# A change to a kernel

A Trainium2 kernel in raw Bass. Each change is traced through the code before it is run; then its result is given, and at the end why.

## The inputs

From the reference program:

~~~python
D_MODEL = 1024
BATCH = 1
SEQ = 512
DEPTH = 1
RMS_EPS = 1e-6
NEG_INF = -1e30
S5_WIDTH = D_MODEL // 2
S5_GROUP = 16
S5_GROUPS = S5_WIDTH // S5_GROUP
S5_STATE = 64
N_Q_HEADS = 16
N_KV_HEADS = 4
HEAD_DIM = 64
Q_PER_KV = N_Q_HEADS // N_KV_HEADS
WINDOW = 128
ATTN_BLOCK = 128
N_BUCKETS = 32
MAX_DISTANCE = 128
PEER_HEADS = 8
PEER_KEY_DIM = 128
N_SUB_KEYS = 128
N_EXPERTS = N_SUB_KEYS * N_SUB_KEYS
PEER_TOPK = 16
PEER_TOKEN_BLOCK = 128
Q_WIDTH = N_Q_HEADS * HEAD_DIM
KV_WIDTH = N_KV_HEADS * HEAD_DIM
GATE_WIDTH = 2 * D_MODEL
IN_WIDTH = S5_WIDTH + Q_WIDTH + 2 * KV_WIDTH + GATE_WIDTH
DEPTH_2 = 2
A_HEADS = 4
A_QK_DIM = 64
A_V_DIM = 2 * A_QK_DIM
B_Q_HEADS = 8
B_KV_HEADS = 2
B_HEAD_DIM = 64
BAND_BLOCK = 128
C_HEADS = 4
C_Q_RANK = 384
C_KV_RANK = 256
C_NOPE_DIM = 128
C_ROPE_DIM = 64
C_V_DIM = 128
ROPE_THETA = 10000.0
Q_BLOCK = 128
MIX_WIDTH = 512
N_BRANCH = 3
D_FF = 2816
EPS = 1e-6
NEG_INF_2 = -1e30
A_QK_COLS = A_HEADS * 2 * A_QK_DIM
def setup_inputs(seed=0):
    out = dict(first_inputs(seed))
    for name, value in second_inputs(seed + 1).items():
        if name != "x":
            out[name + "_2"] = value
    return out
def setup_inputs(seed=0):
    import zlib
    import numpy as np
    out = dict(_drawn_inputs(seed))
    spreads = {}
    factors = {'ln1_g': 7.16,
     'b_gate': 8.0,
     's5_lambda_re': 8.0,
     's5_log_step': 2.674,
     's5_b_re': 3.605,
     's5_b_im': 3.636,
     's5_c_re': 3.603,
     's5_c_im': 3.57,
     'q_norm_g': 8.0,
     'k_norm_g': 8.0,
     'rel_bias_table': 5.329,
     'attn_sinks': 8.0,
     'ln2_g': 8.0,
     'peer_w_query': 2.982,
     'peer_sub_keys': 2.987,
     'peer_u': 3.305,
     'peer_v': 2.954,
     'b_gate_2': 8.0,
     'b_sinks_2': 25.291,
     'c_q_norm_2': 8.0,
     'c_kv_norm_2': 8.0,
     'a_subln_2': 4.993,
     'ffn2_norm_2': 4.389}
    for name, (base, spread) in spreads.items():
        noise = np.random.default_rng([zlib.crc32(name.encode()), seed]).standard_normal(out[name].shape)
        drawn = base * np.exp(spread * noise) if base else spread * noise
        out[name] = __import__('jax').numpy.asarray(drawn.astype(out[name].dtype))
    for name, factor in factors.items():
        out[name] = (out[name] * factor).astype(out[name].dtype)
    return out
~~~

## The kernel

This version passes the check below. Parts that the changes do not touch are left out, as marked.

~~~python
from contextlib import ExitStack
import numpy as np
import concourse.bass as bass
from concourse import mybir
F32 = mybir.dt.float32
F32R = mybir.dt.float32r
U32 = mybir.dt.uint32
ALU = mybir.AluOpType
ACT = mybir.ActivationFunctionType
AX = mybir.AxisListType
P = 128
T = 512
D = 1024
KD = D // P
# ... lines 15 to 18 left out
S5_TILES = 16
S5_CH = 4
S5_GROUPS = 2 * S5_TILES
LAG = 8
STEPS = T // LAG
HEADS1, KV1 = 16, 4
PEER_H, TOPK, SUBK = 8, 16, 128
PICKS = PEER_H * TOPK
FF = 22
AH, BH = 4, 8
C_SCALE = 192.0 ** -0.5
# ... lines 30 to 47 left out
    "in_c": [[(0, 4), (4, 8)]] * 2 + whole(4, 8), "uq": whole(8, 3), "ukv": whole(4, 2), "uv": [[(0, 8)], [], [], []], "gate_c": whole(8, 8), "br_c": whole(8, 4),
    "out": whole(8, 8), "up2": FFN_UP, "down2": FFN_DOWN,
}
# ... lines 51 to 57 stand in the diff
        self.first = []
        self.loads = []
        for j, parts in enumerate(chunks):
            if j % share:
                self.first.append(self.first[-1])
# ... lines 63 to 76 left out
AT_1, TILES_1, CHUNKS_1 = places(STAGES_1, 0)
# ... lines 78 to 88 left out
        self.sem, self.before, self.per = sem, before, per
    def at(self, n, l, extra=0):
        if l is None:
            return n + extra
        if l is END:
            return self.before + DEPTH * self.per + n + extra
        return l * self.per + (self.before + n) + extra
# ... lines 96 to 99 left out
def build(nc, d):
    ctx = ExitStack()
    with ctx:
        base = (nc.sbuf_base + 511) // 512 * 512
        top = [base]
        def at(name, shape, dt, offset):
            return nc.alloc_sbuf_tensor_at(name, shape, dt, offset=offset)
# ... lines 107 to 127 left out
        late = top[0]
        dist_a = sb("dist_a", [P, 7 * P])
        rel_b = sb("rel_b", [P, 3 * P])
        rope_c = sb("rope_c", [P, T])
        rope_s = sb("rope_s", [P, T])
# ... lines 133 to 146 stand in the diff
            def __init__(self, start):
                self.o = start
            def __call__(self, name, shape, dt=F32):
# ... lines 150 to 180 left out
        s5_z = at("s5_z", [P, 2, S5_TILES, STEPS], F32, place(0))
# ... lines 182 to 190 left out
        grow_a = at("grow_a", [P, S5_TILES, 4 * 16], F32, place(12))
        grow_b = at("grow_b", [P, S5_TILES, 4 * 16], F32, place(14))
        to_state = at("to_state", [P, 2, S5_TILES, P], F32, place(8))
# ... lines 194 to 197 left out
        c_pow = at("c_pow", [P, 2, S5_TILES, LAG, 16], F32, place(16))
# ... lines 199 to 201 left out
        c_re = at("c_re", [P, S5_TILES, 32], F32, place(32))
        assert place(33) <= limit
        c_neg = rstd[:].rearrange("p (t c) -> p t c", c=32)
        d_col = at("d_col", [P, S5_GROUPS], F32, late + 2048)
        powers = at("powers", [P, 2, 3, S5_TILES], F32, late + 2048 + 4 * S5_GROUPS)
        a = Area(mark)
        sgh = a("sgh", [P, S5_CH, T], F32R)
        sgl = a("sgl", [P, S5_CH, T], F32R)
        gate1 = a("gate1", [P, KD, T])
        gate_s = at("gate_s", [P, KD, T], F32, base)
# ... lines 212 to 219 stand in the diff
        at_l = at("at_l", [P, 4, T], F32R, mark + 4 * T * 2)
        work1 = at("work1", [P, 2, T], F32, mark + 4 * T * 6)
        mixl1 = at("mixl1", [P, KD, T], F32R, mark + 4 * T * 8)
# ... lines 223 to 261 left out
        row_use = [row_of[:n + 1].count(r) for n, r in enumerate(row_of)]
        row_last = [max([m for m in range(n) if row_of[m] == r], default=None) for n, r in enumerate(row_of)]
        RAW_FREE = 1 + row_of.index("raw")
        ROWS_W_FREE = 1 + max(n for n, r in enumerate(row_of) if r[0] == "w" and r != "work")
        psum = ctx.enter_context(nc.psum_tensor("bank", [P, 8 * T], F32))
        bank = [psum[:, i * T:(i + 1) * T] for i in range(8)]
# ... lines 268 to 274 stand in the diff
            return Signal(ctx.enter_context(nc.semaphore(name)), before, per)
        def sem(name):
            return ctx.enter_context(nc.semaphore(name))
# ... lines 278 to 320 left out
        bias_in = sem("bias_in")
        stored = sem("stored")
        made = sem("made")
# ... lines 324 to 329 stand in the diff
        s5_powers = sem("s5_powers")
        s5_turned = sem("s5_turned")
        s5_copied = sem("s5_copied")
# ... lines 333 to 338 left out
        s5_c_powers = sem("s5_c_powers")
# ... lines 340 to 342 left out
        s5_y_in = [sem(f"s5_y_in{j}") for j in range(S5_CH)]
# ... lines 344 to 365 left out
        def whole_at(at_, j, l, extra=0):
            if at_.share > 1:
                return product.sem, product.at(done(at_.tile0, l) + j + 1, l, extra)
            return product.sem, product.at(done(at_.tile0 + at_.first[j] + len(at_.chunks[j]), l), l, extra)
# ... lines 370 to 411 left out
        def s5v(name):
            return s5c[:, S5_NAMES.index(name), :]
# ... lines 414 to 418 left out
        def _(sp):
            sp.dma_start(c1[:], d["cols1"]).then_inc(c1_loaded, 16)
            for n in range(2):
                half = slice(n * KD // 2, (n + 1) * KD // 2)
# ... lines 423 to 458 left out
            with sp.Fori(0, DEPTH) as l:
                def base_row(name, r):
                    return l * (total_rows[name] * P) + r * P
                def stage_l(stage, source):
                    a_ = AT_L[stage]
# ... lines 464 to 468 left out
                def ffn(up, down):
                    a_, r = AT_L[up], per["w8_l"]
# ... lines 471 to 476 left out
                    a_, r = AT_L[down], per["w2_l"]
# ... lines 478 to 501 left out
        @block.gpsimd
        def _(gp):
# ... lines 504 to 509 stand in the diff
            def low_half(slot, rslot, w):
                step = 2 * P
                for c0 in range(0, w, step):
                    c = slice(c0, min(c0 + step, w))
                    last = gp.tensor_tensor(wl[:, slot, c], raw[:, rslot, c], f32(wh[:, slot, c]), ALU.subtract)
                return last
            def split(n, l, nblk, extra=0, turns=0, behind_fetch=0):
# ... lines 517 to 519 left out
                if l is not None or n >= RING:
                    gp.wait_ge(product.sem, product.at(done(n + 1 - RING, l), l, extra))
# ... lines 522 to 524 left out
                gp.wait_ge(w_loaded[rslot], landed if l is None else l * (16 * TILES_L // RAWS) + landed + turns)
# ... lines 526 to 528 left out
                if behind_fetch:
                    high.then_inc(high_written.sem, 1)
                    gp.wait_ge(high_written.sem, high_written.at(behind_fetch, l))
                else:
                    gp.drain()
                low_half(slot, rslot, w).then_inc(w_split.sem, 1)
            def stage(at_, l):
                for n, (k0, k1) in enumerate(at_.loads):
                    split(at_.tile0 + n, l, k1 - k0)
            def fetch(n):
                if n == 0 or n == TOPK:
                    gp.wait_ge(p_pick, n // TOPK + 1)
                elif n % WINDOW == 0:
                    gp.wait_ge(p_pick, n // WINDOW + 2)
                if row_of[n] == "raw":
                    gp.wait_ge(w_split.sem, w_split.at(TILES_1, None))
                if row_last[n] is not None:
                    gp.wait_ge(p_mixed, row_last[n] + 1)
                elif row_of[n] == "x0":
                    gp.wait_ge(x_half_read, 1)
                elif row_of[n] in ("w1", "w3"):
                    gp.wait_ge(product.sem, product.at(TILES_1 - 2, None))
                elif row_of[n] == "w0":
                    gp.wait_ge(product.sem, product.at(TILES_1, None))
# ... lines 553 to 567 left out
            with gp.Fori(0, DEPTH) as l:
# ... lines 569 to 573 left out
                def ffn(up, down, hi):
                    a_ = AT_L[up]
# ... lines 576 to 595 left out
        def _(pe):
            def linear(at_, j, l, operand, ready=None, extra=(0, 0), share=(0, 1)):
                b, k_use = chunk_bank(at_, j)
                if share[0] == 0 and (l is not None or k_use > 0):
                    pe.wait_ge(acc_read[b].sem, acc_read[b].at(k_use, l, extra[1]))
                last = at_.chunks[j][-1][1] - 1
                for n, (k0, k1) in enumerate(at_.chunks[j]):
                    tile = at_.tile0 + at_.first[j] + n
                    slot = (tile if l is None else TILES_1 + tile) % RING
                    if share[0] == 0:
                        pe.wait_ge(w_split.sem, w_split.at(tile + 1, l, extra[0]))
                    step = (k1 - k0) // share[1] if share[1] > 1 else k1 - k0
                    for k in range(k0 + share[0] * step, k0 + (share[0] + 1) * step):
                        if ready and j == 0:
                            signal, first = ready
                            pe.wait_ge(signal.sem, signal.at(first + k + 1, l))
                        c = slice((at_.block(j) + k - k0) * P, (at_.block(j) + k - k0 + 1) * P)
                        ah, al = operand(k)
                        pe.matmul(bank[b][:], wh[:, slot, c], ah, start=k == 0, stop=False)
                        pe.matmul(bank[b][:], wh[:, slot, c], al, start=False, stop=False)
                        mm = pe.matmul(bank[b][:], wl[:, slot, c], ah, start=False, stop=k == last)
                    if share[0] == share[1] - 1:
                        mm.then_inc(product.sem, 1)
# ... lines 619 to 635 left out
            def normed(k):
# ... lines 637 to 683 left out
            def value_linear(at_, j0, l, operand):
                part = at_.chunks[j0:j0 + NB]
                first = at_.first[j0]
# ... lines 687 to 719 left out
            for j in range(2, 4):
                linear(AT_1["u"], j, None, normed)
            pe.wait_ge(loaded, LOADS)
            wait_turn(None)
            pe.matmul(turn[0:HEADS1, 0:3 * P], tabs[:, 0:HEADS1], tabs[:, HEADS1:], start=True, stop=True).then_inc(turned.sem, 1)
# ... lines 725 to 738 stand in the diff
                                   (c_re, c_neg)[ri][:, t, :], start=ri == 0, stop=ri == 1)
                if t == S5_TILES - 1:
# ... lines 741 to 746 stand in the diff
                for t in range(8 * half, 8 * half + 8):
                    for ri in range(2):
                        for h in range(2):
                            mm = pe.matmul(in_banks[half][ri][64 * h:64 * h + 64, t % 8 * STEPS:(t % 8 + 1) * STEPS],
                                           to_state[:, ri, t, 64 * h:64 * h + 64], u_step[:, 2 * t + h, :], start=True, stop=True)
                mm.then_inc(s5_in, 1)
            def step_out(t):
                if t == 0:
                    pe.wait_ge(s5_lagged, 16 * (LAG - 1))
                    pe.wait_ge(s5_in_read, 2)
                    pe.wait_ge(s5_state, 1)
                    pe.wait_ge(s5_c_powers, 1)
# ... lines 759 to 762 left out
                for ri in range(2):
                    for h in range(2):
                        r = 64 * h
                        mm = pe.matmul(out_banks[t // 8][h][:, cols], c_pow[r:r + 64, ri, t, :, :].rearrange("p a c -> p (a c)"),
                                       s5_h[r:r + 64, ri, t, :], start=False, stop=ri == 1)
# ... lines 768 to 781 stand in the diff
                        m = OUT_WITH.index(i) * KD + n
                        for t in range(m * S5_TILES // (3 * KD), (m + 1) * S5_TILES // (3 * KD)):
                            step_out(t)
                else:
                    linear(AT_1[stage], jj, None, normed)
                if i in TURN_AFTER:
                    if i == TURN_AFTER[0]:
                        pe.wait_ge(s5_powers, 1)
                        pe.wait_ge(turn_read.sem, turn_read.at(1, None))
# ... lines 791 to 796 stand in the diff
                pe.wait_ge(qk_square, j + 1)
                if j < 8:
                    for qb in range(NB):
                        c = HEADS1 * qb + 2 * j
                        mm = pe.matmul(score[0][:, c:c + 2], qk_work[j % 2][:, qb * P:(qb + 1) * P], halves[:, 0:P:64], start=True, stop=True)
# ... lines 802 to 821 left out
            s0, pairs = 0, HEADS1 * NB // 2
# ... lines 823 to 944 left out
            for q in range(WINDOWS):
                tc, part = divmod(q, 4)
# ... lines 947 to 953 left out
                for n in range(q * WINDOW, (q + 1) * WINDOW):
                    first, last = n % PICKS == 0, n % PICKS == PICKS - 1
# ... lines 956 to 1013 left out
                pe.wait_ge(turn_read.sem, turn_read.at(use["turn"], l))
                pe.wait_ge(total_read.sem, total_read.at(use["total"], l))
# ... lines 1016 to 1073 left out
                pe.wait_ge(total_read.sem, total_read.at(use["total"], l))
# ... lines 1075 to 1082 left out
                        pe.wait_ge(turn_read.sem, turn_read.at(use["turn"], l))
# ... lines 1084 to 1126 left out
        def _(act):
# ... lines 1128 to 1145 left out
                act.wait_ge(summed.sem, summed.at(use.next("total"), l))
# ... lines 1147 to 1164 left out
                act.wait_ge(summed.sem, summed.at(use.next("total"), l))
                inverse_root(rstd[:], total[:], D).then_inc(total_read.sem, 1)
            def token_root(l):
                act.wait_ge(turned.sem, turned.at(use.next("turn"), l))
# ... lines 1169 to 1175 left out
            def batch(norms, banks, l, source, ready, width, hi):
# ... lines 1177 to 1185 left out
                for tiles_ in norms:
                    root = batch_work[tiles_[0]]
                    act.activation(root, root, ACT.Exp, scale=-0.5).then_inc(group_root.sem, 1)
# ... lines 1189 to 1197 left out
            def copy_turn(dst, l, src=None):
                act.wait_ge(turned.sem, turned.at(use.next("turn"), l))
                act.activation(dst, turn[:] if src is None else src, ACT.Copy).then_inc(turn_read.sem, 1)
            def gate(at_, j, l, dst, bias):
                act.wait_ge(*whole_at(at_, j, l))
                b, _k = chunk_bank(at_, j)
                act.activation(dst, bank[b][:], ACT.Tanh, bias=bias, scale=0.5).then_inc(acc_read[b].sem, 1)
            def scan_step():
                act.wait_ge(c1_loaded, 16)
                act.activation(s5v("step"), c1[:, 32:48], ACT.Exp).then_inc(s5_act, 1)
            def scan_decay():
                act.wait_ge(s5_sin, 1)
                act.activation(s5v("mag"), s5v("lrs"), ACT.Exp).then_inc(s5_act, 1)
            def scan_turns():
                act.wait_ge(s5_sin, 2)
                act.activation(s5v("sin"), s5v("r"), ACT.Sin).then_inc(s5_act, 1)
                act.activation(s5v("cos"), s5v("rc"), ACT.Sin).then_inc(s5_act, 1)
# ... lines 1215 to 1223 left out
            for j in range(S5_CH):
# ... lines 1225 to 1229 left out
                act.dma_start(d["u_scratch"][j * P:(j + 1) * P, :], u1[:, j, :]).then_inc(s5_u_out, 16)
            act.wait_ge(loaded, LOADS)
            act.wait_ge(xn_ready.sem, xn_ready.at(KD, None))
            act.activation(c_neg, c_im[:], ACT.Copy, scale=-1.0).then_inc(s5_neg, 1)
            def read_beside(i):
                stage, jj = BESIDE_S5[i]
                if stage == "gate_s":
                    gate(AT_1["gate_s"], jj, None, gate_s[:, jj, :], cs[:, jj:jj + 1])
                    return
                dst = {"q": q1[:, jj, :], "k": q1[:, (8 + jj) % 10, :], "v": work[:, 2 + jj % 2, :]}[stage]
                b, _k = chunk_bank(AT_1[stage], jj)
                act.wait_ge(*whole_at(AT_1[stage], jj, None))
                act.activation(dst, bank[b][:], ACT.Copy).then_inc(acc_read[b].sem, 1)
# ... lines 1243 to 1258 stand in the diff
                part = y_step[:, 16 * half:16 * half + 16, :].rearrange("p (t h) n -> p h t n", h=2)
                for h in range(2):
                    act.activation(part[:, h, :, :], out_banks[half][h][:].rearrange("p (t n) -> p t n", n=STEPS), ACT.Gelu).then_inc(s5_gelu, 1)
            def store_steps(half):
                act.wait_ge(s5_gelu, 2 * half + 2)
                gs = slice(16 * half, 16 * half + 16)
                for a_ in range(LAG):
                    act.dma_start(steps_y[a_][:, gs, :], y_step[16 * a_:16 * a_ + 16, gs, :]).then_inc(s5_y_out, 16)
            def load_features(half):
                act.wait_ge(s5_y_out, 16 * LAG * (half + 1))
                for j in (2 * half, 2 * half + 1):
                    act.dma_start(y_feat[:, j, :], d["y_scratch"][j * P:(j + 1) * P, :]).then_inc(s5_y_in[j], 16)
            for i in range(len(BESIDE_S5)):
# ... lines 1272 to 1285 left out
                if i == 0:
                    load_steps()
                    act.wait_ge(brow_ready, 1)
                    act.dma_start(d["bias_rows"].rearrange("h (q m) -> h q m", q=P),
                                  brow.unsqueeze(1).to_broadcast([HEADS1, P, 3 * P])).then_inc(bias_out, 16)
                if i in TURN_AFTER:
# ... lines 1292 to 1299 stand in the diff
                act.wait_ge(*read_at(AT_1["q" if j < 8 else "k"], j if j < 8 else j - 8, None))
                if j >= 2:
                    act.wait_ge(qk_sum, j - 1)
                act.activation(qk_work[j % 2], q1[:, j, :], ACT.Square).then_inc(qk_square, 1)
            def query_root():
                act.wait_ge(qk_sum, 8)
                act.activation(q_rms[:], score[0][:, 0:HEADS1 * NB], ACT.Sqrt, bias=eps[:], scale=1.0 / 64).then_inc(qk_root, 1)
            def key_root(j):
                act.wait_ge(qk_sum, j + 1)
                act.activation(qk_work[2 + j % 2], score[(j + 1) % 2][:], ACT.Sqrt, bias=eps[:], scale=1.0 / 64).then_inc(qk_root, 1)
            for j in range(2):
                head_squares(j)
            for j in range(4):
# ... lines 1313 to 1316 left out
                act.activation(work[:, j % 2, :], bank[b][:], ACT.Tanh, scale=0.5).then_inc(acc_read[b].sem, 1)
# ... lines 1318 to 1321 left out
                    head_squares(2 * j + 2 + n)
            query_root()
            for j in range(8, 10):
# ... lines 1325 to 1338 stand in the diff
                            p_ = p_tile_1(i)[:, (2 * n + (g == 0 and n == 0)) * P:(2 * n + 2) * P]
                            act.activation(p_, p_, ACT.Exp, bias=stat[:, c + n:c + n + 1], accum_out=stat[:, 8 + c + n:9 + c + n])
                        act.activation(stat[:, 16 + c:18 + c], stat[:, c:c + 2], ACT.Exp,
                                       bias=c1[:, 48 + h:49 + h]).then_inc(exp_ready.sem, 1)
# ... lines 1343 to 1348 left out
            for k in range(KD):
                gain2 = c1[:, C1["ln2"] + k:C1["ln2"] + k + 1]
                high_and_square(k, None, gain2, read_at(AT_1["out"], k, None), False)
                act.activation(xn[:, k, :], x[:, k, :], ACT.Copy, scale=gain2).then_inc(scaled_x, 1)
            act.wait_ge(summed.sem, summed.at(use.next("total"), None))
            act.activation(token_rms[:], total[:, 0:NB], ACT.Sqrt, bias=eps[:], scale=1.0 / D).then_inc(total_read.sem, 1)
# ... lines 1355 to 1375 left out
            for q in range(WINDOWS):
# ... lines 1377 to 1382 left out
                for g, size in enumerate(sizes):
# ... lines 1384 to 1390 left out
                    for n in range(n0, n0 + size):
                        if n >= DIAGS:
                            act.wait_ge(p_mixed, n - DIAGS + 1)
                        act.activation(diag[:, n % DIAGS, :], ident[:], ACT.Copy, scale=weight[:, n:n + 1]).then_inc(p_diag, 1)
# ... lines 1395 to 1407 left out
            with act.Fori(0, DEPTH) as l:
# ... lines 1409 to 1423 left out
                def ffn(up, down, following):
                    root(l)
                    at_ = AT_L[up]
                    first = 0 if up == "up1" else FF
# ... lines 1428 to 1462 left out
                batch(BATCH_A, BANKS_A, l, lambda k: oraw[:, k, :], lambda k: (total_read.sem, total_read.at(use["total"] - 3 + k, l)),
                      [P] * AH, lambda k: oh[:, k, :])
# ... lines 1465 to 1467 left out
                for s in range(items_b + 5):
# ... lines 1469 to 1473 left out
                    if s < items_b and s % 2 == 0:
                        act.wait_ge(max_ready.sem, max_ready.at(16 + s // 2 + 1, l))
                        for i in (s, s + 1):
# ... lines 1477 to 1480 left out
                            act.activation(stat[:, 16 + i % 4:17 + i % 4], stat[:, i % 4:i % 4 + 1], ACT.Exp,
                                           bias=lc[:, LC["sink"] + h:LC["sink"] + h + 1]).then_inc(exp_ready.sem, 1)
# ... lines 1483 to 1512 left out
                for s in range(18):
                    if s < 16:
                        act.wait_ge(max_ready.sem, max_ready.at(32 + s + 1, l))
                        act.activation(work[:, s % 4, :], score[s % 2][:], ACT.Exp, bias=stat[:, s % 4:s % 4 + 1],
                                                    scale=C_SCALE, accum_out=stat[:, 8 + s % 4:9 + s % 4]).then_inc(exp_ready.sem, 1)
# ... lines 1518 to 1543 left out
        def _(dve):
# ... lines 1545 to 1554 left out
            def norm(n, l, src, gain, emit):
                first = use["xn"]
# ... lines 1557 to 1560 left out
                            dve.wait_ge(total_read.sem, total_read.at(use.next("total"), l))
# ... lines 1562 to 1569 left out
            def batch(norms, l, full, gain, hi, lo):
                first = use["xn"]
# ... lines 1572 to 1611 left out
            def normalise(t, l, slot, w, sink):
                dve.wait_ge(exp_ready.sem, exp_ready.at(t + 1, l))
                s_, r_ = stat[:, 8 + slot:9 + slot], stat[:, 24 + slot:25 + slot]
# ... lines 1615 to 1631 left out
            MAGIC, TURN = 12582912.0, 2 * np.pi
            TURN_HI = 6.28125
            dve.tensor_scalar(s5v("kk"), s5v("ths"), 1.0 / TURN, MAGIC, ALU.mult, ALU.add)
            settle()
            dve.tensor_scalar(s5v("kk"), s5v("kk"), -MAGIC, None, ALU.add)
# ... lines 1637 to 1647 left out
            nr, rden, cr, ci, kk = (s5v(n_) for n_ in ("nr", "rden", "cr", "ci", "kk"))
# ... lines 1649 to 1671 left out
            for k in range(2):
                p_, q_ = powers[:, 0, k, :], powers[:, 1, k, :]
# ... lines 1674 to 1683 left out
            wide = [P, S5_TILES, 16]
# ... lines 1685 to 1692 left out
            def grow(k, src, dst, w, temps, ops):
                p_, q_ = (powers[:, ri, k, :].unsqueeze(2).to_broadcast([P, S5_TILES, w]) for ri in range(2))
                ta, tb = (t_[:, :, 0:w] for t_ in temps)
                dve.tensor_tensor(dst[0], src[0], p_, ALU.mult)
                dve.tensor_tensor(ta, src[1], q_, ALU.mult)
                dve.tensor_tensor(dst[1], src[1], p_, ALU.mult)
                dve.tensor_tensor(tb, src[0], q_, ALU.mult)
                settle()
                dve.tensor_tensor(dst[0], dst[0], ta, ops[0])
                dve.tensor_tensor(dst[1], dst[1], tb, ops[1])
                settle()
            def lags(t_, a_, b_):
                return [t_[:, ri, :, a_:b_, :].rearrange("p t j c -> p t (j c)") for ri in range(2)]
            for k, (a_, b_, c_) in enumerate(((6, 7, 8), (4, 6, 8), (0, 4, 8))):
                grow(k, lags(b_pow, b_, c_), lags(b_pow, a_, b_), 16 * (b_ - a_), (grow_a, grow_b), (ALU.subtract, ALU.add))
            dve.memset(stat[:, 62:63], 0.0).then_inc(s5_powers, 1)
            dve.wait_ge(loaded, LOADS)
            dve.wait_ge(turned.sem, turned.at(use.next("turn"), None))
# ... lines 1711 to 1745 stand in the diff
                dve.tensor_tensor(kk, kk, kk, ALU.mult)
                settle()
            dve.tensor_copy(s5_decay[:], kk.unsqueeze(2).to_broadcast([P, S5_TILES, STEPS]))
# ... lines 1749 to 1752 left out
            dve.tensor_tensor(diagonal, d_col[96:P, :].unsqueeze(2).to_broadcast(grid),
                              ident[96:P, P - 16:P].unsqueeze(1).to_broadcast(grid), ALU.mult)
            settle()
            dve.wait_ge(s5_lags, 1)
            lag_0 = lagged[:, :, LAG - 1, :]
            summed_lags = turn.rearrange("p (g c) -> p g c", c=16)
            dve.tensor_copy(lag_0[0:96], summed_lags[0:96])
# ... lines 1760 to 1765 stand in the diff
                c_, s_, z0, z1 = (flat(t_) for t_ in (start_c[:, tiles_, :], start_s[:, tiles_, :], s5_z[:, 0, tiles_, :], s5_z[:, 1, tiles_, :]))
                b0, b1 = in_banks[half]
                dve.wait_ge(s5_in, half + 1)
                dve.tensor_tensor(z0, c_, b0[:], ALU.mult)
                dve.tensor_tensor(z1, s_, b0[:], ALU.mult)
                dve.tensor_tensor(work[:, 0, :], s_, b1[:], ALU.mult)
                dve.tensor_tensor(work[:, 1, :], c_, b1[:], ALU.mult).then_inc(s5_in_read, 1)
# ... lines 1773 to 1781 left out
            c_, s_ = start_c[:, :, 0:STEPS - 1], start_s[:, :, 0:STEPS - 1]
# ... lines 1783 to 1786 left out
            dve.tensor_tensor(t0, s_, z3, ALU.mult)
            dve.tensor_tensor(h_im, s_, z2, ALU.mult)
            dve.tensor_tensor(t1, c_, z3, ALU.mult)
            settle()
            dve.tensor_tensor(h_re, h_re, t0, ALU.add)
# ... lines 1792 to 1814 stand in the diff
                split(y_feat[:, j, :], yh[:, j, :], yl[:, j, :]).then_inc(op_ready.sem, 1)
                settle()
            def key_norm(j):
# ... lines 1818 to 1822 left out
            for j in range(4):
                dve.wait_ge(*read_at(AT_1["glu"], 2 * j + 1, None))
                t_ = work[:, 2 + j % 2, :]
                if j == 0:
                    dve.wait_ge(turn_read.sem, turn_read.at(3, None))
                readout(AT_1["glu"], 2 * j, None,
                        lambda ps, t_=t_, j=j: dve.scalar_tensor_tensor(t_, work[:, j % 2, :], 1.0, ps, ALU.add, ALU.mult))
                settle()
                split(t_, sgh[:, j, :], sgl[:, j, :], 0.5).then_inc(op_ready.sem, 1)
# ... lines 1832 to 1837 left out
            for j in range(8):
                dve.wait_ge(*read_at(AT_1["gate_s"], j, None))
                readout(AT_1["br_s"], j, None,
                        lambda ps, j=j: dve.scalar_tensor_tensor(by_lag(mix1[:, j, :]), by_lag(gate_s[:, j, :]), 1.0,
# ... lines 1842 to 1846 left out
            pairs = HEADS1 * NB // 2
            s0 = 0
            dve.wait_ge(bias_in, 16)
            for t in range(pairs // 2 + 3):
                if t < pairs // 2:
                    c = 4 * (t % 2)
                    for i in (2 * t, 2 * t + 1):
# ... lines 1854 to 1856 left out
                        for n in range(2):
                            k0 = P if g == 0 and n == 0 else 2 * n * P
                            q_ = HEADS1 * (2 * g + n) + h
# ... lines 1860 to 1876 left out
                    dve.wait_ge(summed.sem, summed.at(use.next("total"), None))
                    split(total[:], q1h[:, (t - 4) // 2, :], attended_low((t - 4) // 2)).then_inc(total_read.sem, 1)
                if 1 <= t < pairs // 2 + 1:
# ... lines 1880 to 1886 left out
                    for i in (2 * t - 2, 2 * t - 1):
                        g = item_1(i)[1]
                        for n in range(2):
                            p_ = p_tile_1(i)[:, (2 * n + (g == 0 and n == 0)) * P:(2 * n + 2) * P]
                            ins = dve.tensor_scalar(p_, p_, r_[:, 2 * (i % 2) + n:2 * (i % 2) + n + 1], None, ALU.mult)
                        ins.then_inc(prob_ready.sem, 1)
            for j in range(8):
                dve.wait_ge(*read_at(AT_1["gate_a"], j, None))
                readout(AT_1["br_a"], j, None,
                        lambda ps, j=j: dve.scalar_tensor_tensor(work[:, 2 + j % 2, :], gate1[:, j, :], 1.0, ps, ALU.add, ALU.mult))
# ... lines 1897 to 1905 left out
            dve.wait_ge(total_read.sem, total_read.at(use.next("total"), None))
# ... lines 1907 to 1981 left out
            def add_block(tc):
                dve.wait_ge(p_turn, tc + 1)
                for h in range(2):
                    part = x[:, 4 * h:4 * h + 4, tc * P:(tc + 1) * P]
# ... lines 1986 to 2028 left out
            for half in range(2):
                dve.wait_ge(p_turn, NB + half)
                for k in range(4 * half, 4 * half + 4):
                    c = PEER_OUT + k
                    part = x[:, k, (NB - 1) * P:NB * P]
# ... lines 2034 to 2039 left out
            with dve.Fori(0, DEPTH) as l:
                use = Counter()
                def rstd_ready():
                    dve.wait_ge(total_read.sem, total_read.at(use.next("total"), l))
# ... lines 2044 to 2049 left out
                def ffn(up, down, gain):
# ... lines 2051 to 2055 left out
                    with dve.Fori(0, 11) as i:
                        for p in range(2):
                            a_, h_ = work[:, p, :], work[:, 2 + p, :]
# ... lines 2059 to 2071 left out
                def branch(br, first):
                    for j in range(8):
                        dve.wait_ge(gate_ready.sem, gate_ready.at("abc".index(br) * KD + j + 1, l))
                        g_ = gates[:, j, :]
                        if first:
                            readout(AT_L[f"br_{br}"], j, l,
                                    lambda ps, j=j, g_=g_: dve.scalar_tensor_tensor(mix[:, j, :], g_, 1.0, ps, ALU.add, ALU.mult))
# ... lines 2079 to 2106 left out
                    dve.wait_ge(summed.sem, summed.at(use.next("total"), l))
# ... lines 2108 to 2131 left out
                for s in range(2):
                    q_, k_ = lc[:, a0 + 128 * s:a0 + 128 * s + 64], lc[:, a0 + 128 * s + 64:a0 + 128 * s + 128]
# ... lines 2134 to 2147 left out
                for s in range(18):
                    if s < 16:
                        h, qb = divmod(s, NB)
                        w0 = (2 * s) % 4
                        bias = dist_a[:, (3 - qb) * P:(3 - qb) * P + T]
# ... lines 2153 to 2173 left out
                        dve.wait_ge(summed.sem, summed.at(use.next("total"), l))
# ... lines 2175 to 2192 left out
                for t in range(items_b // 2 + 3):
# ... lines 2194 to 2211 left out
                    if 1 <= t < items_b // 2 + 1:
# ... lines 2213 to 2219 left out
                        for i in (2 * t - 2, 2 * t - 1):
                            lo_, hi_ = keys_b(i)
                            p_ = p_tile_b(i)[:, 0:(hi_ - lo_) * P]
# ... lines 2223 to 2284 left out
LC = {"ffn1": 0, "mix": 8, "ffn2": 16, "b_gate": 24, "subln": 48, "cq": 49, "ckv": 52, "sink": 54, "lam_init": 62, "rest": 63, "lam": 64}
# ... lines 2286 to 2298 left out
def layout(i):
# ... lines 2300 to 2320 left out
    for ri, (bn, cn) in enumerate((("s5_b_re", "s5_c_re"), ("s5_b_im", "s5_c_im"))):
        bv, cv = g(bn)[0], g(cn)[0].transpose(0, 2, 1)
        for half in range(2):
            r, ch = slice(64 * half, 64 * half + 64), slice(16 * half, 16 * half + 16)
# ... lines 2325 to 2340 left out
    pairs = np.arange(2 * FF * P).reshape(2, FF, P).transpose(1, 0, 2).reshape(-1)
# ... lines 2342 to 2382 left out
def kernel(**inputs):
# ... lines 2384 to 2389 left out
    flat = nc.dram_tensor("bias_scratch", (HEADS1, P * 3 * P), F32, kind="Internal").ap()
# ... lines 2391 to 2396 left out
~~~

## The check

Each version is built for the chip and then run in the instruction-level simulator with its race detector on. The run must end, and the outputs must be finite and agree with the reference within bounds. A version can fail by a data race, a semaphore race, a deadlock, NaN or inf, wrong values, a read of memory that it has not written, or a refusal by the build. The simulator fills memory that was never written with NaN and refuses most reads of bytes that still belong to an earlier tile.

## Change 1, to the kernel above

~~~diff
--- before.py
+++ after.py
@@ -51,7 +51,7 @@
 FFN_HI = 2 * FF + 8 * len(W2_PARTS) - RING
 HI_STAGES = ("in_b", "in_c", "ukv", "uv", "out")
 BESIDE_S5 = [("q", j) for j in range(8)] + [("k", j) for j in range(2)] + [("v", j) for j in range(2)] + [("gate_s", j) for j in range(8)]
-TURN_AFTER, LAGS_WITH, IN_WITH, OUT_WITH = (2, 3), (4, 5), 6, (15, 16, 17)
+TURN_AFTER, LAGS_WITH, IN_AFTER, SHIFT_AFTER, OUT_WITH = (2, 3), 3, 5, (5, 6), (15, 16, 17)
 class Place:
     def __init__(self, tile0, chunk0, chunks, share):
         self.tile0, self.chunk0, self.chunks, self.share = tile0, chunk0, chunks, share
@@ -133,14 +133,14 @@
         stat = sb("stat", [P, 64])
         rstd = sb("rstd", [P, T])
         small = sb("small", [P, 8])
-        tick, eps, warm = small[:, 0:4], small[:, 4:5], small[:, 5:6]
+        tick, eps, warm, quarter = small[:, 0:4], small[:, 4:5], small[:, 5:6], small[:, 6:7]
         iota = sb("iota", [P, TOPK])
         sk = at("sk", [P, PEER_H, SUBK], F32, late + 4 * 10 * P)
         halves = at("halves", [P, P], F32, late + 4 * 7 * P)
         q_rms = at("q_rms", [P, HEADS1 * NB], F32, late + 4 * 8 * P)
         q_scale = at("q_scale", [P, HEADS1 * NB], F32, late + 4 * 8 * P + 256)
         s5c = at("s5c", [P, 14, S5_TILES], F32, late)
-        turns = at("turns", [P, 2, 9, S5_TILES], F32, late + 4 * 14 * S5_TILES)
+        steps = at("steps", [P, STEPS], F32, late + 4 * 14 * S5_TILES)
         region = (top[0] + 511) // 512 * 512
         limit = nc.sbuf_usable_end
         class Area:
@@ -212,8 +212,7 @@
         start_c = at("start_c", [P, S5_TILES, STEPS], F32, base + 4 * 4 * T)
         start_s = at("start_s", [P, S5_TILES, STEPS], F32, base + 4 * 6 * T)
         s5_decay = at("s5_decay", [P, S5_TILES, STEPS], F32, base + 4 * 2 * T)
-        start_a = at("start_a", [P, S5_TILES, STEPS // 2], F32, base)
-        start_b = at("start_b", [P, S5_TILES, STEPS // 2], F32, base + 4 * T)
+        angle = at("angle", [P, S5_TILES, STEPS], F32, base)
         qk_work = [qk_tiles[:, n, :] for n in range(4)]
         mix1 = at("mix1", [P, KD, T], F32, a.o)
         q1h = at("q1h", [P, 12, T], F32R, region)
@@ -268,7 +267,7 @@
         duo = [psum[:, 2 * i * T:2 * (i + 1) * T] for i in (0, 1)]
         summing = psum[:, 6 * T:8 * T]
         score, turn, total = bank[4:6], bank[6], bank[7]
-        four = (turn, total, score[0], score[1])
+        turn_banks = (turn, total, score[0], score[1], total, score[0], score[1], total)
         in_banks = ((score[0], score[1]), (total, turn))
         out_banks = ((turn, total), (score[0], score[1]))
         def sig(name, before, per):
@@ -324,6 +323,7 @@
         s5_sin = sem("s5_sin")
         s5_act = sem("s5_act")
         s5_zero = sem("s5_zero")
+        s5_steps = sem("s5_steps")
         s5_neg = sem("s5_neg")
         s5_u_out = sem("s5_u_out")
         s5_u_in = sem("s5_u_in")
@@ -504,6 +504,8 @@
             gp.memset(ones[:], 1.0).then_inc(made, 1)
             gp.memset(tick[:], 0.0).then_inc(made, 1)
             gp.memset(eps[:], EPS).then_inc(made, 1)
+            gp.memset(quarter[:], float(np.pi / 2))
+            gp.iota(steps[:], [[1, STEPS]], base=0, channel_multiplier=0, allow_small_or_imprecise_dtypes=True).then_inc(s5_steps, 1)
             gp.iota(iota[:], [[1, TOPK]], base=0, channel_multiplier=0, allow_small_or_imprecise_dtypes=True)
             gp.memset(lagged[:, :, 0:LAG - 1, :], 0.0).then_inc(s5_zero, 1)
             gp.wait_ge(made, 3)
@@ -725,14 +727,14 @@
             def turn_powers(n):
                 ri, q = divmod(n, 4)
                 if n >= 4:
-                    pe.wait_ge(s5_copied, n - 3)
+                    pe.wait_ge(s5_copied, max(4, n - 2))
                 for t in range(4 * q, 4 * q + 4):
-                    mm = pe.transpose(four[n % 4][:, t % 4 * P:(t % 4 + 1) * P],
+                    mm = pe.transpose(turn_banks[n][:, t % 4 * P:(t % 4 + 1) * P],
                                       b_pow[:, ri, t, :, :].rearrange("p j c -> p (j c)"), ident[:])
                 mm.then_inc(s5_turned, 1)
             def lag_matrix(t):
                 if t == 0:
-                    pe.wait_ge(s5_copied, 8)
+                    pe.wait_ge(s5_copied, 1)
                     pe.wait_ge(s5_neg, 1)
                 for ri in range(2):
                     mm = pe.matmul(turn[:, t * 32:(t + 1) * 32], b_pow[:, ri, t, :, :].rearrange("p j c -> p (j c)"),
@@ -741,6 +743,7 @@
                     mm.then_inc(s5_lags, 1)
             def steps_in(half):
                 if half == 0:
+                    pe.wait_ge(s5_copied, 8)
                     pe.wait_ge(s5_u_in, 16 * LAG)
                 else:
                     pe.wait_ge(s5_lag_read, 1)
@@ -768,14 +771,11 @@
                 if t % 8 == 7:
                     mm.then_inc(s5_out, 1)
             for i, (stage, jj) in enumerate(BESIDE_S5):
-                if i in LAGS_WITH:
+                if i == LAGS_WITH:
                     for n in range(KD):
                         linear(AT_1[stage], jj, None, normed, share=(n, KD))
-                        lag_matrix(LAGS_WITH.index(i) * KD + n)
-                elif i == IN_WITH:
-                    for half in range(2):
-                        steps_in(half)
-                        linear(AT_1[stage], jj, None, normed, share=(half, 2))
+                        lag_matrix(2 * n)
+                        lag_matrix(2 * n + 1)
                 elif i in OUT_WITH:
                     for n in range(KD):
                         linear(AT_1[stage], jj, None, normed, share=(n, KD))
@@ -791,6 +791,9 @@
                         pe.wait_ge(total_read.sem, total_read.at(1, None))
                     for n in range(4):
                         turn_powers(4 * TURN_AFTER.index(i) + n)
+                if i == IN_AFTER:
+                    steps_in(0)
+                    steps_in(1)
             pe.wait_ge(s5_gelu, 4)
             values(2, None, lambda f: work[:, 2 + f, :], AT_1["v"], 0)
             def head_sums(j):
@@ -1243,16 +1246,20 @@
             def copy_powers(n):
                 ri, q = divmod(n, 4)
                 act.wait_ge(s5_turned, n + 1)
-                act.activation(to_state[:, ri, 4 * q:4 * q + 4, :].rearrange("p t s -> p (t s)"), four[n % 4][:],
+                act.activation(to_state[:, ri, 4 * q:4 * q + 4, :].rearrange("p t s -> p (t s)"), turn_banks[n][:],
                                ACT.Copy).then_inc(s5_copied, 1)
             def load_steps():
                 act.wait_ge(s5_u_out, 16 * S5_CH)
                 for a_ in range(LAG):
                     act.dma_start(u_step[16 * a_:16 * a_ + 16, :, :], steps_u[a_]).then_inc(s5_u_in, 16)
-            def shift_lags():
+            def start_turns():
+                act.wait_ge(s5_sin, 3)
+                act.activation(start_s[:], angle[:], ACT.Sin, scale=-6.283185)
+                act.activation(start_c[:], start_c[:], ACT.Sin, bias=quarter[:], scale=-6.283185).then_inc(s5_act, 1)
+            def shift_lags(part):
                 act.wait_ge(s5_zero, 1)
                 act.wait_ge(s5_lag_read, 1)
-                for a_ in range(LAG - 1):
+                for a_ in ((0, 1, 2), (3, 4, 5, 6))[part]:
                     act.dma_start(lagged[0:16 * (a_ + 1), :, a_, :], lagged[16 * (LAG - 1 - a_):P, :, LAG - 1, :]).then_inc(s5_lagged, 16)
             def gelu_steps(half):
                 act.wait_ge(s5_out, half + 1)
@@ -1292,8 +1299,10 @@
                     act.wait_ge(s5_neg, 1)
                     for n in range(4):
                         copy_powers(4 * TURN_AFTER.index(i) + n)
-                if i == IN_WITH:
-                    shift_lags()
+                    if i == TURN_AFTER[0]:
+                        start_turns()
+                if i in SHIFT_AFTER:
+                    shift_lags(SHIFT_AFTER.index(i))
             for f in range(2):
                 copy_turn(v1[:, :, f * P:(f + 1) * P], None, turn[:].rearrange("p (b e) -> p b e", b=NB))
             def head_squares(j):
@@ -1325,14 +1334,18 @@
                 key_root(j)
             act.wait_ge(*whole_at(AT_1["br_s"], 7, None))
             pairs = HEADS1 * NB // 2
-            for j in range(pairs + 5):
-                if 4 <= j < pairs + 4:
-                    i = j - 4
+            def copy_probs(i):
+                if 0 <= i < pairs:
                     lo = (1 - item_1(i)[1]) * P
                     copy_turn(pt1[:, i % 2, lo:T], None, turn[:, lo:T])
+            for j in range(pairs + 5):
+                if j % 2 == 0 or j >= pairs:
+                    copy_probs(j - 4)
                 if j < pairs and j % 2 == 0:
                     act.wait_ge(max_ready.sem, max_ready.at(j // 2 + 1, None))
                     for i in (j, j + 1):
+                        if i > j:
+                            copy_probs(j - 3)
                         h, g = item_1(i)
                         c = 2 * (i % 4)
                         for n in range(2):
@@ -1711,35 +1724,17 @@
             dve.tensor_tensor(brow, turn[0:HEADS1, 0:3 * P], nmask[:], ALU.add).then_inc(turn_read.sem, 1)
             settle()
             dve.memset(stat[:, 62:63], 0.0).then_inc(brow_ready, 1)
-            dve.tensor_copy(turns[:, 0, 0, :], s5v("cos"))
-            dve.tensor_copy(turns[:, 1, 0, :], s5v("sin"))
-            settle()
-            for k in range(8):
-                c_, s_ = turns[:, 0, k, :], turns[:, 1, k, :]
-                dve.tensor_tensor(nr, c_, c_, ALU.mult)
-                dve.tensor_tensor(kk, s_, s_, ALU.mult)
-                dve.scalar_tensor_tensor(turns[:, 1, k + 1, :], c_, 2.0, s_, ALU.mult, ALU.mult)
-                settle()
-                dve.tensor_tensor(turns[:, 0, k + 1, :], nr, kk, ALU.subtract)
-                settle()
-            dve.memset(start_c[:, :, 0:1], 1.0)
-            dve.memset(start_s[:, :, 0:1], 0.0)
-            settle()
-            first = LAG.bit_length() - 1
-            for k in range(STEPS.bit_length() - 1):
-                n = 1 << k
-                bc = turns[:, 0, first + k, :].unsqueeze(2).to_broadcast([P, S5_TILES, n])
-                bs = turns[:, 1, first + k, :].unsqueeze(2).to_broadcast([P, S5_TILES, n])
-                oc, os_, nc_, ns = start_c[:, :, 0:n], start_s[:, :, 0:n], start_c[:, :, n:2 * n], start_s[:, :, n:2 * n]
-                ta, tb = start_a[:, :, 0:n], start_b[:, :, 0:n]
-                dve.tensor_tensor(nc_, oc, bc, ALU.mult)
-                dve.tensor_tensor(ta, os_, bs, ALU.mult)
-                dve.tensor_tensor(ns, os_, bc, ALU.mult)
-                dve.tensor_tensor(tb, oc, bs, ALU.mult)
-                settle()
-                dve.tensor_tensor(nc_, nc_, ta, ALU.subtract)
-                dve.tensor_tensor(ns, ns, tb, ALU.add)
-                settle()
+            dve.wait_ge(s5_steps, 1)
+            dve.tensor_scalar(kk, s5v("r"), LAG / TURN, None, ALU.mult)
+            settle()
+            wide = [P, S5_TILES, STEPS]
+            dve.tensor_tensor(angle[:], kk.unsqueeze(2).to_broadcast(wide), steps[:].unsqueeze(1).to_broadcast(wide), ALU.mult)
+            settle()
+            dve.tensor_scalar(start_c[:], angle[:], MAGIC, None, ALU.add)
+            settle()
+            dve.scalar_tensor_tensor(angle[:], start_c[:], -MAGIC, angle[:], ALU.add, ALU.subtract)
+            settle()
+            dve.scalar_tensor_tensor(start_c[:], angle[:], -1.0, angle[:], ALU.mult, ALU.max).then_inc(s5_sin, 1)
             dve.tensor_tensor(kk, s5v("mag"), s5v("mag"), ALU.mult)
             settle()
             for k in range(2):
@@ -1760,6 +1755,25 @@
             dve.tensor_tensor(lag_0[96:P], summed_lags[96:P], diagonal, ALU.add)
             settle()
             dve.memset(stat[:, 62:63], 0.0).then_inc(s5_lag_read, 1)
+            temps = grow_a, grow_b
+            dve.wait_ge(s5_turned, 8)
+            for half in range(2):
+                r, ch = slice(64 * half, 64 * half + 64), slice(16 * half, 16 * half + 16)
+                p_, q_ = (powers[r, ri, 0, :].unsqueeze(2).to_broadcast([64, S5_TILES, 16]) for ri in range(2))
+                ta, tb = (t_[r, :, 0:16] for t_ in temps)
+                d0, d1 = (c_pow[r, ri, :, 0, :] for ri in range(2))
+                dve.tensor_tensor(d0, c_re[r, :, ch], p_, ALU.mult)
+                dve.tensor_tensor(ta, c_neg[r, :, ch], q_, ALU.mult)
+                dve.tensor_tensor(d1, c_neg[r, :, ch], p_, ALU.mult)
+                dve.tensor_tensor(tb, c_re[r, :, ch], q_, ALU.mult)
+                settle()
+                dve.tensor_tensor(d0, d0, ta, ALU.add)
+                dve.tensor_tensor(d1, d1, tb, ALU.subtract)
+            settle()
+            for k, (a_, b_) in enumerate(((0, 1), (0, 2), (0, 4))):
+                grow(k, lags(c_pow, a_, b_), lags(c_pow, b_, 2 * b_), 16 * b_, temps, (ALU.add, ALU.subtract))
+            dve.memset(stat[:, 62:63], 0.0).then_inc(s5_c_powers, 1)
+            dve.wait_ge(s5_act, 5)
             flat = lambda t_: t_.rearrange("p t n -> p (t n)")
             for half in range(2):
                 tiles_ = slice(8 * half, 8 * half + 8)
@@ -1792,23 +1806,6 @@
             dve.tensor_tensor(h_im, h_im, t1, ALU.subtract)
             settle()
             dve.memset(stat[:, 62:63], 0.0).then_inc(s5_state, 1)
-            temps = s5_z[:, 0, :, :], s5_z[:, 1, :, :]
-            for half in range(2):
-                r, ch = slice(64 * half, 64 * half + 64), slice(16 * half, 16 * half + 16)
-                p_, q_ = (powers[r, ri, 0, :].unsqueeze(2).to_broadcast([64, S5_TILES, 16]) for ri in range(2))
-                ta, tb = (t_[r, :, 0:16] for t_ in temps)
-                d0, d1 = (c_pow[r, ri, :, 0, :] for ri in range(2))
-                dve.tensor_tensor(d0, c_re[r, :, ch], p_, ALU.mult)
-                dve.tensor_tensor(ta, c_neg[r, :, ch], q_, ALU.mult)
-                dve.tensor_tensor(d1, c_neg[r, :, ch], p_, ALU.mult)
-                dve.tensor_tensor(tb, c_re[r, :, ch], q_, ALU.mult)
-                settle()
-                dve.tensor_tensor(d0, d0, ta, ALU.add)
-                dve.tensor_tensor(d1, d1, tb, ALU.subtract)
-            settle()
-            for k, (a_, b_) in enumerate(((0, 1), (0, 2), (0, 4))):
-                grow(k, lags(c_pow, a_, b_), lags(c_pow, b_, 2 * b_), 16 * b_, temps, (ALU.add, ALU.subtract))
-            dve.memset(stat[:, 62:63], 0.0).then_inc(s5_c_powers, 1)
             dve.wait_ge(s5_out, 2)
             for j in range(S5_CH):
                 dve.wait_ge(s5_y_in[j], 16)
~~~

### Trace

1. Hunks in order.
 - Constants: `TURN_AFTER=(2,3)`, `LAGS_WITH=3`, `IN_AFTER=5`, `SHIFT_AFTER=(5,6)`, `OUT_WITH` unchanged.
 - SBUF: `quarter` is column 6 of `small`; `steps` replaces `turns`; `angle` replaces `start_a` and `start_b`.
 - PSUM: `turn_banks` replaces `four`. New semaphore `s5_steps`.
 - Pool: a memset of `quarter` and an iota of `steps`.
 - PE: new waits in `turn_powers`, `lag_matrix` and `steps_in`; the lag matrices run beside stage 3, `steps_in` after stage 5.
 - ACT: `copy_powers` uses `turn_banks`; `start_turns` is added; `shift_lags` is split; `copy_probs` moves.
 - DVE: start angles computed by Sin instead of doubling; the C-power block moves ahead of the scan, with temps `grow_a, grow_b` in place of the two halves of `s5_z`.

2. `steps` and `angle` placement. `steps` starts at late + 4*14*16 = late+896 and takes 64*4 = 256 bytes, ending at late+1152. `d_col` starts at late+2048, so it fits in the former `turns` space. `angle` takes 16*64*4 = 4096 bytes from base, and `s5_decay` begins at base + 4*2*512 = base+4096. They touch without overlap.

3. Is `quarter` or `steps` read before it is written? Pool writes `quarter`, then `steps` with `.then_inc(s5_steps, 1)`. The Trainium skill (GPSIMD reference) says a core takes its next instruction after its own share of the last, and an instruction completes when all eight cores are done. So the iota's increment also covers `quarter`. DVE waits `s5_steps` 1, then raises `s5_sin`; ACT reads `quarter` after `act.wait_ge(s5_sin, 3)`. Closed.

4. Bank reuse in `turn_powers`. n=0..3 take turn, total, score0, score1. n=4 takes total and waits for max(4,2)=4 copies, while only copy 1 (count 2) is needed. n=5 takes score0, waits 4, needs 3. n=6 takes score1, waits 4, needs 4. n=7 takes total, waits 5, needs copy 4, which is count 5. All are covered.

5. Lag matrices. At i=3 PE issues `lag_matrix(2*n)` and `lag_matrix(2*n+1)` for n=0..7, so t=0..15. They write `turn`, last copied at n=0, and `pe.wait_ge(s5_copied, 1)` covers that. The n=4..7 transposes follow and avoid `turn`, so DVE can read the lags meanwhile. At i=5, `steps_in(0)` needs `s5_copied` 8 and writes score0/score1; `steps_in(1)` needs `s5_lag_read` 1 before writing total and turn. `s5_lag_read` comes from DVE after `s5_lags`, issued at i=3. No cycle appears there.

6. Start angles. kk = r*8/TURN, angle = kk*m. Adding and removing MAGIC gives round(a); `angle` becomes round(a)-a, and Sin with scale -6.283185 gives sin(2*pi*a). `start_c` becomes max(-f, f) = |f|, and Sin of pi/2 - 2*pi*|f| is the cosine, with its argument in [-pi/2, pi/2]. `s5_act` counts 1 (step), 2 (decay), 3 and 4 (turns), 5 (starts). DVE waits 5 before the first scan product. This agrees.

7. `shift_lags`: part 0 issues 3 DMAs and part 1 issues 4, 7 in all. PE waits 16*(8-1) = 112. This agrees.

8. The moved C-power block: what bytes do its temps hold? The declarations are `grow_a` [P,16,64] F32 at `place(12)`, `grow_b` the same at `place(14)`, and `to_state` [P,2,16,128] F32 at `place(8)`. The body of `place` is left out, but sizes fix the unit: `grow_a` is 4096 bytes for a step of 2; `c_re` is 16*32*4 = 2048 bytes from 32 with `assert place(33) <= limit`; `c_pow` is 2*16*8*16*4 = 16384 bytes from 16. One unit is 2048 bytes. `to_state` is 2*16*128*4 = 16384 bytes, 8 units, so it spans places 8 to 16. Its ri=0 half is 8 to 12, ri=1 is 12 to 16. Therefore `grow_a` is exactly `to_state[:,1,0:8,:]` and `grow_b` is `to_state[:,1,8:16,:]`.

9. Who touches these bytes, and when? The earlier use in the B-power `grow` ends before `s5_powers`, which PE awaits before the first transpose, so that sharing is ordered. In the new block, ACT writes `to_state[:, 1, 4*q:4*q+4, :]` for n=4..7, each after `act.wait_ge(s5_turned, n + 1)`. DVE starts writing `ta` and `tb` after `dve.wait_ge(s5_turned, 8)`. Both may proceed once `s5_turned` is 8: DVE's first `ta` write and ACT's n=7 copy (q=3, t=12..15, inside `grow_b`) wait on the same increment, and `tb` writes `grow_b`.

10. Could another wait order DVE after ACT's copies? DVE's nearest earlier waits are `s5_lags` 1 (raised at i=3, before the n=4..7 transposes), `s5_steps` and `turned`. None involves `s5_copied` 8. The later `dve.wait_ge(s5_act, 5)` comes after the block, and `start_turns` runs at i=2, before copies 4..7. So nothing orders the DVE writes and ACT's copy 7.

11. The reader side is also open. `steps_in` reads `to_state[:, ri, t, 64*h:64*h+64]` for ri=1 after `s5_copied` 8 and, for half 1, `s5_lag_read` 1, which is raised before the C-power block. PE's matmuls and the `grow` temporaries are therefore unordered. DVE waits `s5_in` only after the block. Even if ACT copies first, DVE overwrites ri=1 turned powers before or while PE reads them, so the imaginary state would be wrong as well. The old temps, `s5_z`, were free by then and had no such sharing.

12. Remaining place: `copy_probs`. pairs = 16*4/2 = 32. At j=0 it is called with -4 and -3 and does nothing. At j=4 it copies 0, then 1 between exps 4 and 5. At j=30 it copies 26 and 27; j=32..35 copy 28..31. Each item is copied once in order, with `pt1` slot i%2. The PE schedule for these turns is left out, so ordering there is not decided, and it comes much later.

13. Weighing. The DVE temps alias the imaginary half of `to_state`, with no wait between DVE's writes, ACT's copies and PE's reads. That ordering gap exists on every schedule, and the race detector should meet it at the first writes to `grow_b` or `grow_a`, before wrong values reach any output. No earlier fault was found. The forecast is a data race on `to_state`.

Verdict before the run: it fails with a data race (chance of passing: 4 in 100).

### Result

The version failed with a data race.

~~~text
RaceCondition: Single-core race (core 0)
WRITE(grow_a_107) without proper synchronization with prior op WRITE(to_state_109) which is Activation instruction #53, but this WRITE is only synchronized with Activation instructions through #52.
Prior Instruction I-15104 : ACT Activation wait:S[s5_turned]>=6 out=[dt.float32@to_state_109_set+2560:[[4096, 128], [1, 512]]] in=[dt.float32@bank_set+2048:[[4096, 128], [1, 512]], 0, 1, 0] func=ActivationFunctionType.Copy  update:S[s5_copied]++1
Current Instruction I-19258 : DVE TensorTensor out=[dt.float32@grow_a_107_set:[[1024, 64], [64, 16], [1, 16]]] in=[dt.float32@rstd_69_set:[[512, 64], [32, 16], [1, 16]], dt.float32@powers_120_set+48:[[96, 64], [1, 16], [0, 16]]] op=AluOpType.mult 
~~~

## Trying a fix

Steps 9 to 11 found this: Activation #53, the n=5 copy into `to_state` (+2560), is unordered with DVE's first `ta` write into `grow_a`; #52, copy n=4, is covered. DVE must wait for copies and PE's reads; `s5_in` 2 supplies both without moving the block behind the scan.

~~~diff
--- before.py
+++ after.py
@@ -1757,5 +1757,5 @@
             dve.memset(stat[:, 62:63], 0.0).then_inc(s5_lag_read, 1)
             temps = grow_a, grow_b
-            dve.wait_ge(s5_turned, 8)
+            dve.wait_ge(s5_in, 2)
             for half in range(2):
                 r, ch = slice(64 * half, 64 * half + 64), slice(16 * half, 16 * half + 16)
~~~

PE raises `s5_in` to 2 after both `steps_in` halves, which follow `s5_copied` 8 and all transposes, so copies and readers of `to_state` precede the temporaries. PE's remaining prerequisite from DVE, `s5_lag_read`, is raised before the new wait, and `s5_c_powers` is needed only by stage 15, so no cycle appears. Left-out placements and the moved `copy_probs` could still hide a second fault; these weigh less than the closed gap. Chance of passing: 85 in 100.

The patched version passed the check.

The pass confirms that `s5_in` 2 closes the gap in the simulator; the patched version was not run on a chip. It is a cure: the wait covers ACT's copies and both halves of PE's reads, as `grow_a` and `grow_b` together need. It gives up the block's overlap with `steps_in`. The `s5_z` halves used before the change are another place to mend, if left-out placements allow.

## Why change 1 failed

Two engines' accesses to the same bytes, at least one a write, need a wait that covers the earlier access. The rule rests on the race message and the code; the Trainium skill (architecture overview) adds that engines run in parallel and unsynchronised access to the same memory is a real hazard. Before the change the block ran after the scan, behind both `s5_in` waits, with `s5_z` as temps. A chip would be exposed too.

The trace in hindsight. Steps 8 and 9 decided it: the sizes put the temps on the imaginary half of `to_state`, and the `s5_turned` wait does not cover ACT's last copies. Step 9 singled out copy 7, but copies 5 and 6 are equally uncovered. Copy 4 is covered, because PE waits for five copies before the n=7 transposes that raise `s5_turned` to 8; step 13 is too broad where it finds no wait between DVE's writes and ACT's copies. Step 11 says too much when it has DVE overwrite the powers before or while PE reads them: with nothing to order the two, PE could also read first. That second gap was not reported; in the patched version the wait on `s5_in` 2 closes it as well. Step 8 inferred the unit of `place` from sizes, and the message bears the overlap out. The pass shows that the checker meets no fault in step 12's turn copies or in the earlier angle and bank steps.

To carry over. When a block moves earlier and takes new scratch, work out in bytes which tensors share that scratch, then check that its wait covers the last write and read of each: a wait on the producer of a copy's input (`s5_turned`) does not by itself cover the copy (`s5_copied`), nor the matmuls that read the copy (`s5_in`).
